# A change to a kernel

A Trainium2 kernel in raw Bass. Each change is traced through the code before it is run; then its result is given, and at the end why.

## The inputs

From the reference program:

~~~python
D_MODEL = 1024
BATCH = 1
SEQ = 128
DEPTH = 2
DEC_BATCH = 1
DEC_SEQ = 128
PAST_LEN = 128
GRID_W = 64
D_CONV = 512
N_HEADS = 8
HEAD_DIM = 64
V_DIM = 2 * HEAD_DIM
ATTN_W = N_HEADS * V_DIM
AXIS_DIM = HEAD_DIM // 2
ROPE_BASE = 10000.0
Q_BLOCK = 128
D_FF = 2816
N_EXPERTS = 8
TOP_K = 2
D_FF_EXPERT = 1408
N_DENSE = (DEPTH + 1) // 2
N_MOE = DEPTH // 2
ALPHA = (2 * DEPTH) ** 0.25
BETA = (8 * DEPTH) ** -0.25
LN_EPS = 1e-5
D_IN = 3 * D_CONV + 3 * ATTN_W + 2 * D_MODEL
IN_SPLITS = [D_CONV, 2 * D_CONV, 3 * D_CONV, 3 * D_CONV + ATTN_W, 3 * D_CONV + 2 * ATTN_W,
             3 * D_CONV + 3 * ATTN_W, 3 * D_CONV + 3 * ATTN_W + D_MODEL]
kernel_name = 'hybrid_diffusion_conv_diffattn_step'
_drawn_inputs = setup_inputs
def setup_inputs(seed: int = 0) -> dict:
    key = jax.random.key(seed)
    ks = iter(jax.random.split(key, 40))
    def nrm(shape, scale):
        return jax.random.normal(next(ks), shape, jnp.float32) * scale
    d = D_MODEL
    return {
        'x_prompt': nrm((BATCH, SEQ, d), 1.0),
        'x_sample': nrm((DEC_BATCH, DEC_SEQ, d), 1.0),
        'cache_k': nrm((DEC_BATCH, DEPTH, N_HEADS, PAST_LEN, V_DIM), 1.0),
        'cache_v': nrm((DEC_BATCH, DEPTH, N_HEADS, PAST_LEN, V_DIM), 1.0),
        'c': nrm((DEC_BATCH, d), 1.0),
        'c_ctx': nrm((d,), 1.0),
        'ln_in_g': 1.0 + nrm((d,), 0.02),
        'ln_in_b': nrm((d,), 0.02),
        'ada_w': nrm((DEPTH, d, 6 * d), 0.5 * d ** -0.5),
        'ada_b': nrm((DEPTH, 6 * d), 0.02),
        'w_in': nrm((DEPTH, d, D_IN), d ** -0.5),
        'conv_w': nrm((DEPTH, 3, D_CONV), 0.5),
        'conv_b': nrm((DEPTH, D_CONV), 0.02),
        'w_conv_out': nrm((DEPTH, D_CONV, d), D_CONV ** -0.5),
        'lam_q1': nrm((DEPTH, HEAD_DIM), 0.1),
        'lam_k1': nrm((DEPTH, HEAD_DIM), 0.1),
        'lam_q2': nrm((DEPTH, HEAD_DIM), 0.1),
        'lam_k2': nrm((DEPTH, HEAD_DIM), 0.1),
        'subln_g': 1.0 + nrm((DEPTH, V_DIM), 0.02),
        'w_attn_out': nrm((DEPTH, ATTN_W, d), ATTN_W ** -0.5),
        'w_out': nrm((DEPTH, d, d), BETA * d ** -0.5),
        'ln1_g': 1.0 + nrm((DEPTH, d), 0.02),
        'ln1_b': nrm((DEPTH, d), 0.02),
        'ln2_g': 1.0 + nrm((DEPTH, d), 0.02),
        'ln2_b': nrm((DEPTH, d), 0.02),
        'ffn_w_gate': nrm((N_DENSE, d, D_FF), d ** -0.5),
        'ffn_w_up': nrm((N_DENSE, d, D_FF), d ** -0.5),
        'ffn_w_down': nrm((N_DENSE, D_FF, d), BETA * D_FF ** -0.5),
        'moe_router': nrm((N_MOE, d, N_EXPERTS), d ** -0.5),
        'moe_w_gate': nrm((N_MOE, N_EXPERTS, d, D_FF_EXPERT), d ** -0.5),
        'moe_w_up': nrm((N_MOE, N_EXPERTS, d, D_FF_EXPERT), d ** -0.5),
        'moe_w_down': nrm((N_MOE, N_EXPERTS, D_FF_EXPERT, d), BETA * D_FF_EXPERT ** -0.5),
    }
def setup_inputs(seed=0):
    import zlib
    import numpy as np
    out = dict(_drawn_inputs(seed))
    spreads = {}
    factors = {'ln_in_b': 2.677,
     'conv_b': 31.312,
     'lam_q1': 7.013,
     'lam_k1': 8.0,
     'lam_q2': 6.765,
     'lam_k2': 8.0,
     'subln_g': 39.687,
     'ln_in_g': 2.774}
    for name, (base, spread) in spreads.items():
        noise = np.random.default_rng([zlib.crc32(name.encode()), seed]).standard_normal(out[name].shape)
        drawn = base * np.exp(spread * noise) if base else spread * noise
        out[name] = __import__('jax').numpy.asarray(drawn.astype(out[name].dtype))
    for name, factor in factors.items():
        out[name] = (out[name] * factor).astype(out[name].dtype)
    return out
~~~

## The kernel

This version passes the check below. Parts that the changes do not touch are left out, as marked.

~~~python
import math
from contextlib import ExitStack
import concourse.bass as bass
from concourse import mybir
F32 = mybir.dt.float32
F32R = mybir.dt.float32r
ALU = mybir.AluOpType
ACT = mybir.ActivationFunctionType
AX_X = mybir.AxisListType.X
P = 128
D = 1024
KD = D // P
T = 128
G = 2
DEPTH = 2
# ... lines 16 to 24 left out
COL = 512
D_IN = 6656
IN_BLOCKS = D_IN // COL
ADA_BLOCKS = 6 * D // COL
QUAD = 4
QUADS = DEPTH * ADA_BLOCKS // QUAD
WIDE = (COL, COL, FF - 2 * COL)
ALPHA = (2 * DEPTH) ** 0.25
EPS = 1e-5
SCALE = HD ** -0.5
SLOTS = 3
# ... lines 36 to 43 left out
B_GB, B_GC, B_U, B_Q, B_K, B_V, B_GCONV, B_GATTN = 0, 1, 2, 3, 5, 7, 9, 11
V_CW, V_CB, V_SG, V_LAYER = 0, 12, 16, 17
V_LN = V_CW + V_LAYER * DEPTH
N_VEC = 5 * DEPTH + 8 + 1
def program(nc, a, out):
    with ExitStack() as ctx:
        def sb(name, shape, dt=F32):
            return ctx.enter_context(nc.sbuf_tensor(name, shape, dt))
        def sem(name):
            return ctx.enter_context(nc.semaphore(name))
# ... lines 54 to 56 left out
        xT_hi = sb("xT_hi", [P, KD, G, T], F32R)
        xT_lo = sb("xT_lo", [P, KD, G, T], F32R)
        hT_hi = sb("hT_hi", [P, KF, G, T], F32R)
        hT_lo = sb("hT_lo", [P, KF, G, T], F32R)
        work = sb("work", [P, IN_BLOCKS, G * COL])
        x = sb("x", [P, G, D])
# ... lines 63 to 65 left out
        ident = sb("ident", [P, P])
        ada_rows = sb("ada_rows", [P, 2, COL])
        pick = sb("pick", [P, G * QUAD])
        cond = sb("cond", [P, G, KD])
        cond_st = sb("cond_st", [P, KD, 32 + G * (QUAD - 1)])
        adaT = sb("adaT", [P, DEPTH, 6, KD, G])
        modA = sb("modA", [P, 2 * DEPTH, KD, G])
        modB = sb("modB", [P, 2 * DEPTH, KD, G])
# ... lines 74 to 85 left out
        sublng = sb("sublng", [P, DEPTH])
# ... lines 87 to 90 left out
        r_raw = sb("r_raw", [P, KD, NE])
        r_hi = sb("r_hi", [P, KD, 66], F32R)
        r_lo = sb("r_lo", [P, KD, 66], F32R)
        iota = sb("iota", [P, NE])
        rt = sb("rt", [P, 8, G, NE])
        rs = sb("rs", [P, 8, G])
        one_hot = sb("one_hot", [P, G, NE])
        before = sb("before", [P, P])
        all_ones = sb("all_ones", [P, P])
        over = sb("over", [P, 5, NE])
        wide = sb("wide", [P, 3, 2 * NE])
        row_f = sb("row_f", [P, 2, G])
        row_no = sb("row_no", [P, 2, G], mybir.dt.uint32)
        plan_f = sb("plan_f", [P, 8])
        plan = sb("plan", [P, 8], mybir.dt.int32)
        pad = sb("pad", [P, G, T + 2])
        cv = sb("cv", [P, G, T])
# ... lines 108 to 113 stand in the diff
        modulated = flat[:, B_Q * 1024:(B_Q + 2) * 1024].rearrange("p (g k t) -> p g k t", g=G, k=KD)
        gate_bc = [[flat[:, b * 1024:(b + 1) * 1024] for b in bs] for bs in ((B_K, B_K + 1), (B_U, B_GATTN + 1))]
        h = flat[:, B_GCONV * 1024:B_GCONV * 1024 + G * FF].rearrange("p (g f) -> p g f", g=G)
        tokens = flat[:, B_K * 1024:(B_K + 2) * 1024].rearrange("p (g d) -> p g d", g=G)
        logits = flat[0:NE, B_GCONV * 1024 + FF + G * T:B_GCONV * 1024 + FF + 2 * G * T]
        x_slot, y_slot = tokens[:, 0, :], tokens[:, 1, :]
        best_y = [flat[:, b * 1024:(b + 2) * 1024].rearrange("p (g d) -> p g d", g=G) for b in (B_Q, B_GCONV)]
        att = flat[:, B_GATTN * 1024:(B_GATTN + 2) * 1024]
        e_buf = att[:, 0:1024].rearrange("p (b s k) -> p b s k", b=2, s=2)
        p_buf = att[:, 1024:1536].rearrange("p (b k) -> p b k", b=2)
        pT_buf = att[:, 1536:2048].rearrange("p (b k) -> p b k", b=2)
        vec_rows, bias_rows, c_rows = (flat[:, 12288 + i * P:12288 + (i + 1) * P] for i in range(3))
        ln_gb = [flat[:, b * 1024:(b + 2) * 1024].rearrange("p (w d) -> p w d", w=2) for b in (B_GCONV, 0, 0, 0, 0)]
        rope_t = flat[:, B_U * 1024:(B_U + 1) * 1024]
        sq = lamv[:, 0:2, :].rearrange("p a d -> p (a d)")
        def blk(b, g):
            return work[:, b, g * COL:(g + 1) * COL]
# ... lines 131 to 148 left out
        raw_in = [[sem(f"raw_in{i}_{u}") for u in range(2)] for i in range(SLOTS)]
        hi_done = sem("hi_done")
        lo_done = sem("lo_done")
        parts_free = sem("parts_free")
        in_out0 = sem("in_out0")
        in_out1 = sem("in_out1")
        ld_vec, ld_x, ld_small, ld_lam = sem("ld_vec"), sem("ld_x"), sem("ld_small"), sem("ld_lam")
        ld_c, ld_cache, ld_ln = sem("ld_c"), sem("ld_cache"), sem("ld_ln")
        stored, kv_kept = sem("stored"), sem("kv_kept")
        ident_ok, const_ok = sem("ident_ok"), sem("const_ok")
        pool_s, dve_s, act_s = sem("pool_s"), sem("dve_s"), sem("act_s")
        c_zero, c_t, silu_ok, cond_zero, ada_sum, ada_out = (
            sem(n) for n in ("c_zero", "c_t", "silu_ok", "cond_zero", "ada_sum", "ada_out"))
        vec_t, vec_ok = sem("vec_t"), sem("vec_ok")
        stats_ok, std_ok, nmr_ok, xhat_ok, x_ok = (sem(n) for n in ("stats_ok", "std_ok", "nmr_ok", "xhat_ok", "x_ok"))
        group_out = sem("group_out")
        ada_cols, ada_kept, coef_ok = sem("ada_cols"), sem("ada_kept"), sem("coef_ok")
        xhat_t, mod_act, mod_dve, mod_hi, mod_ok = (sem(n) for n in ("xhat_t", "mod_act", "mod_dve", "mod_hi", "mod_ok"))
        gcu_ok, conv_t, conv_f, conv_hi, conv_ok = (
            sem(n) for n in ("gcu_ok", "conv_t", "conv_f", "conv_hi", "conv_ok"))
        conv_out = sem("conv_out")
        lam_dot, lam_exp, roped = sem("lam_dot"), sem("lam_exp"), sem("roped")
        j_qk, j_qkT, j_s, j_max, j_exp, j_p, j_pT, j_pTc, j_o, j_oc, j_sq = (
            sem(n) for n in ("j_qk", "j_qkT", "j_s", "j_max", "j_exp", "j_p", "j_pT", "j_pTc", "j_o", "j_oc", "j_sq"))
# ... lines 173 to 179 stand in the diff
        y_ok, y_sent, y_kept, y_gated = (sem(n) for n in ("y_ok", "y_sent", "y_kept", "y_gated"))
        y_in = [[sem(f"y_in{i}_{g}") for g in range(G)] for i in range(2)]
        r_zero, r_parts, r_mm, r_row, r_col, r_max, r_exp = (
            sem(n) for n in ("r_zero", "r_parts", "r_mm", "r_row", "r_col", "r_max", "r_exp"))
        Q_LAYER = (IN_BLOCKS + 5) // SLOTS
        Q_EXPERT = PER_EXPERT // SLOTS
        turn0 = [0, Q_LAYER + DENSE_PARTS * Q_EXPERT]
        N_FIXED = (turn0[1] + Q_LAYER) * SLOTS
        TICKS = PARTS * IN_BLOCKS
        STEP0 = 2 * PARTS + 2
        LATE_GATE = 9
        GCU_AT = PARTS * LATE_GATE
        CONV_AT = [GCU_AT + 1 + 3 * c for c in range(KC)]
        def job_at(tick, behind):
# ... lines 194 to 213 left out
        for l in range(DEPTH):
# ... lines 215 to 224 left out
        RAW0 = DEPTH * ADA_BLOCKS // SLOTS
# ... lines 226 to 231 left out
        FULL = (COL, 4)
        KINDS = [(n, 4) for n in WIDE for _ in range(2)] + [(COL, k1 - k0) for k0, k1 in DOWN]
        def cut(kind, unit):
            n, chunks = kind
# ... lines 236 to 245 left out
        def _(sp):
            def free(i):
                if i >= 2 * SLOTS:
                    kind, n, half = stream[i - 2 * SLOTS]
                    if kind == "ada":
# ... lines 251 to 258 left out
            def rows(w, half, k0, k1):
                return w[k0 * P:k1 * P, half * COL:(half + 1) * COL].rearrange("(k p) n -> p k n", p=P), k1 - k0, COL
            def expert_part(j, half, wg, wu, wd):
                if j < 2 * CHUNKS:
                    return columns((wg, wu)[j % 2], half, j // 2 * COL, WIDE[j // 2])
                return rows(wd, half, *DOWN[j - 2 * CHUNKS])
            def source(kind, n, half):
                if kind == "ada":
                    return columns(a["ada_w"][n // ADA_BLOCKS], half, n % ADA_BLOCKS * COL, COL)
                l = int(n >= turn0[1] * SLOTS)
                r = n - turn0[l] * SLOTS
                if r < IN_BLOCKS:
                    return columns(a["w_in"][l], half, ORDER_IN[r] * COL, COL)
# ... lines 272 to 290 left out
            for i, (kind, n, half) in enumerate(stream):
                free(i)
                r, part, _ = seat(i)
                fill(r, part, *source(kind, n, half))
# ... lines 295 to 318 left out
        def _(pool):
# ... lines 320 to 326 left out
            then(pool.memset(ident[:, :], 0.0))
            then(pool.affine_select(out=ident[:, :], in_=ident[:, :], compare_op=ALU.not_equal, fill=1.0, base=0,
# ... lines 329 to 340 left out
            pool.dma_start(bias_rows[0:DEPTH * 6 * KD, :], a["ada_b"].rearrange("l (n p) -> (l n) p", p=P)).then_inc(ld_vec, 16)
            for l in range(DEPTH):
# ... lines 343 to 347 left out
            for n, (g, b) in enumerate(((a["ln_in_g"], a["ln_in_b"]), (a["ln1_g"][0], a["ln1_b"][0]),
                                        (a["ln2_g"][0], a["ln2_b"][0]), (a["ln1_g"][1], a["ln1_b"][1]))):
                vec(V_LN + n * 16, g, KD)
                vec(V_LN + n * 16 + KD, b, KD)
# ... lines 352 to 360 left out
            def rests(q, s, kind=FULL):
                pool.wait_ge(lo_done, q * (PARTS * SLOTS) + PARTS * s)
                for unit in range(PARTS):
                    at, n = cut(kind, unit)
# ... lines 365 to 370 left out
            def load_ln(n):
                g, b = [(a["ln_in_g"], a["ln_in_b"]), (a["ln1_g"][0], a["ln1_b"][0]), (a["ln2_g"][0], a["ln2_b"][0]),
                        (a["ln1_g"][1], a["ln1_b"][1]), (a["ln2_g"][1], a["ln2_b"][1])][n]
                pool.dma_start(ln_gb[n][:, 0, :], g.unsqueeze(0).to_broadcast([P, D])).then_inc(ld_ln, 16)
                pool.dma_start(ln_gb[n][:, 1, :], b.unsqueeze(0).to_broadcast([P, D])).then_inc(ld_ln, 16)
# ... lines 376 to 382 left out
            for l in range(DEPTH):
                if l:
                    pool.wait_ge(j_sq, JOBS * l)
                for i, name in enumerate(("lam_q1", "lam_k1", "lam_q2", "lam_k2")):
                    pool.dma_start(lamv[:, i, :], a[name][l].unsqueeze(0).to_broadcast([P, HD])).then_inc(ld_lam, 16)
                pool.wait_ge(in_out0, IN_BLOCKS * l + 1)
                if l == 0:
                    load_ln(0)
                pool.dma_start(cache[:, 0], a["cache_k"][0, l].rearrange("h t d -> t h d")).then_inc(ld_cache, 16)
                pool.dma_start(cache[:, 1], a["cache_v"][0, l].rearrange("h t d -> t h d")).then_inc(ld_cache, 16)
                make_x(2 * l)
                pool.wait_ge(in_out0, IN_BLOCKS * l + 6)
                for i, (b0, o) in enumerate(((B_K, out[2]), (B_V, out[3]))):
                    for half in range(2):
                        pool.dma_start(o[0, l, 4 * half:4 * half + 4].rearrange("h t d -> t h d"),
# ... lines 398 to 403 stand in the diff
                    make_x(1)
                    load_ln(2)
                    then(pool.memset(x_slot, 0.0))
                    for i in range(PASSES + 1):
                        pool.dma_start(x_rows[i * P:(i + 1) * P, :], x_slot).then_inc(rows_zero, 16)
                    for p in range(NE, PASSES):
                        pool.dma_start(y_rows[p * P:(p + 1) * P, :], x_slot).then_inc(rows_zero, 16)
                    pool.wait_ge(rows_zero, 16 * (PASSES + 1 + PASSES - NE))
                    rests(turn0[1], 0)
            pool.wait_ge(rows_ok, 1)
            for g in range(G):
                pool.wait_ge(xt_ok, 2 * g + 2)
                for i in range(2):
                    pool.indirect_dma_start(x_rows, bass.IndirectOffsetOnAxis(ap=row_no[:, i, g:g + 1], axis=0),
# ... lines 418 to 425 left out
            for g in range(G):
                pool.wait_ge(x_ok, 2 * DEPTH + g + 1)
                pool.dma_start(out[g][0], x[:, g, :]).then_inc(stored, 16)
            pool.wait_ge(stored, 16 * G)
            pool.wait_ge(kv_kept, 64 * DEPTH)
        @block.scalar
        def _(act):
# ... lines 433 to 437 left out
            def hi(q, s, units=range(PARTS), kind=FULL):
                for unit in units:
                    at, n = cut(kind, unit)
# ... lines 441 to 445 left out
                    nc.scalar.activation(w_hi[:, unit, 0:n], raw[:, r, at:at + n], ACT.Copy).then_inc(hi_done, 1)
# ... lines 447 to 449 left out
            def ln_scale(n, g):
                act.wait_ge(nmr_ok, G * n + g + 1)
                if n % 2 == 1:
                    act.wait_ge(kv_kept, 64 * (n // 2 + 1))
                nc.scalar.activation(xhat[:, g, :], x[:, g, :], ACT.Identity, bias=nmr[:, g:g + 1], scale=rstd[:, g:g + 1])\
                    .then_inc(xhat_ok, 1)
            def modulate(n, g):
# ... lines 457 to 463 left out
                nc.scalar.activation(xT_hi[:, :, g, :], modulated[:, g, :, :], ACT.Copy).then_inc(mod_hi, 1)
            def to_next(n, q):
                hi(q, 0, (0, 1))
                ln_std(n, 0)
                ln_scale(n, 0)
                hi(q, 0, (2,))
                act.wait_ge(coef_ok, n + 1)
                modulate(n, 0)
                hi(q, 0, (3,))
                ln_std(n, 1)
                ln_scale(n, 1)
                modulate(n, 1)
            def ada_copy(i):
                act.wait_ge(ada_sum, 2 * QUAD * (i + 1))
# ... lines 478 to 488 stand in the diff
                    ahead = j < PER_EXPERT - 1 or not last
                    if ahead:
                        hi(nq, ns, (0, 1), n)
                    if j in (2, 4, 6):
                        c = j // 2 - 1
                        k0, k1 = DOWN[c]
                        act.wait_ge(hT_t, ec * CHUNKS + (c + 1))
                        for g in range(G):
                            ins = nc.scalar.activation(hT_hi[:, k0:k1, g, :],
                                                       bank[2 + g][:, 0:(k1 - k0) * T].rearrange("p (k t) -> p k t", t=T),
                                                       ACT.Copy)
                        ins.then_inc(hT_hi_ok, 1)
                    if ahead:
                        hi(nq, ns, (2, 3), n)
                    if j in (0, 2, 4):
                        n = WIDE[j // 2]
                        multiplied(act, q + j // SLOTS, j % SLOTS)
                        for g in range(G):
                            ins = nc.scalar.activation(h[:, g, j // 2 * COL:j // 2 * COL + n], bank[g][:, 0:n], ACT.Silu)
                        ins.then_inc(g_silu, 1)
            def gathered(p):
                for i in range(2):
                    act.wait_ge(gx_t, p + 1)
                    nc.scalar.activation(xT_hi[:, 4 * i:4 * i + 4, 0, :], four(bank[i]), ACT.Copy).then_inc(gx_hi, 1)
            def one_pass(q, p, last):
                for j in range(PER_EXPERT):
                    nq, ns, n = q + (j + 1) // SLOTS, (j + 1) % SLOTS, (KINDS + [FULL])[j + 1]
                    ahead = j < PER_EXPERT - 1 or not last
                    if j in (3, 5, 7):
# ... lines 518 to 520 left out
                        nc.scalar.activation(hT_hi[:, k0:k1, 0, :], bank[4 + c % 2][:, 0:(k1 - k0) * T].rearrange("p (k t) -> p k t", t=T),
                                             ACT.Copy).then_inc(hT_hi_ok, 1)
# ... lines 523 to 526 left out
                    if j == 8:
                        act.wait_ge(y_sent, p * 16 + 16)
                        multiplied(act, q + j // SLOTS, j % SLOTS, 1)
                        nc.scalar.activation(y_slot[:, 0:COL], bank[6][:, :], ACT.Copy).then_inc(y_ok, 1)
                    if ahead:
                        hi(nq, ns, (2, 3), n)
                    if j == 8:
                        multiplied(act, q + j // SLOTS, j % SLOTS)
                        nc.scalar.activation(y_slot[:, COL:2 * COL], bank[7][:, :], ACT.Copy).then_inc(y_ok, 1)
                    if j in (0, 2, 4):
                        c, n = j // 2, WIDE[j // 2]
                        multiplied(act, q + j // SLOTS, j % SLOTS)
                        nc.scalar.activation(h[:, 0, c * COL:c * COL + n], bank[c % 2][:, 0:n], ACT.Silu).then_inc(g_silu, 1)
            act.wait_ge(c_zero, 1)
            act.dma_start(c_rows[0:KD, :], a["c_ctx"].rearrange("(n p) -> n p", p=P)).then_inc(ld_c, 16)
            act.dma_start(c_rows[KD:2 * KD, :], a["c"][0].rearrange("(n p) -> n p", p=P)).then_inc(ld_c, 16)
            act.wait_ge(c_t, 1)
            nc.scalar.activation(cond[:, :, :], bank[7][:, 0:2 * KD].rearrange("p (g k) -> p g k", g=G), ACT.Silu).then_inc(silu_ok, 1)
# ... lines 545 to 547 left out
            nc.scalar.activation(cond_st[:, :, at:at + G], cond[:, :, :].rearrange("p g k -> p k g"), ACT.Copy).then_inc(silu_ok, 1)
# ... lines 549 to 556 left out
            nc.scalar.activation(r_hi[:, :, 0:NE], r_raw[:, :, :], ACT.Copy).then_inc(r_parts, 1)
            for l in range(DEPTH):
# ... lines 559 to 564 left out
                def evacuated(pos):
                    b, banks = ORDER_IN[pos], in_banks(pos)
                    multiplied(act, *slot(l, pos))
                    if b < B_GCONV:
                        if b == B_V:
                            act.wait_ge(x_ok, 2 * l + 1)
                        nc.scalar.activation(blk(b, 0), banks[0][:, :], ACT.Copy).then_inc(in_out0, 1)
# ... lines 572 to 574 left out
                def conv_part(c):
                    act.wait_ge(conv_f, KC * l + c + 1)
                    nc.scalar.activation(hT_hi[:, c, :, :], conv_res(c), ACT.Copy).then_inc(conv_hi, 1)
                def qk_kept(j):
# ... lines 579 to 582 left out
                    nc.scalar.activation(qkT[:, j % 2, 0:n], bank[QK][:, 0:n], ACT.Copy).then_inc(j_qkT, 1)
# ... lines 584 to 602 left out
                def heads_turned(some):
                    for i in some:
                        act.wait_ge(oT_t, 4 * l + i + 1)
                        k0 = 4 - 4 * (i // 2)
                        nc.scalar.activation(hT_hi[:, k0:k0 + 4, i % 2, :], four(bank[i]), ACT.Copy,
                                             scale=sublng[:, l:l + 1]).then_inc(oT_hi, 1)
                def merged_turned(l, some):
                    for i in some:
                        act.wait_ge(m_t, 4 * l + i + 1)
                        nc.scalar.activation(xT_hi[:, 4 * (i // 2):4 * (i // 2) + 4, i % 2, :], four(bank[i]), ACT.Copy)\
# ... lines 613 to 625 left out
                    if job_at(tick, 1) is not None:
                        exponentials(job_at(tick, 1))
                    if job_at(tick, 5) is not None:
                        squares(job_at(tick, 5))
                    if tick == STEP0 + 2 * JOBS:
                        evacuated(LATE_GATE)
                    if conv_at(tick - 2) is not None:
                        conv_part(conv_at(tick - 2))
                    if tick == STEP0 + 2 * JOBS + 4:
                        for half in range(2):
                            heads_std(half)
                q0 = turn0[l] + IN_BLOCKS // SLOTS
                hi(q0, 2, (0, 1))
                heads_turned((0, 1))
# ... lines 640 to 654 stand in the diff
                    for e in range(DENSE_PARTS):
                        expert(q0 + e * Q_EXPERT, e, e + 1 == DENSE_PARTS)
                    nc.scalar.activation(sd[:, G:G + 1], eps_c[:, 0:1], ACT.Sqrt)
                    to_next(2, turn0[1])
                else:
                    act.wait_ge(r_max, 1)
                    for g in range(G):
                        ins = nc.scalar.activation(rt[:, 1, g, :], rt[:, 0, g, :], ACT.Exp, bias=rs[:, 0, g:g + 1],
                                                   accum_out=rs[:, 1, g:g + 1])
                    ins.then_inc(r_exp, 1)
                    for i in range(4):
                        act.wait_ge(xt_t, i + 1)
                        nc.scalar.activation(tokens[:, i // 2, i % 2 * COL:(i % 2 + 1) * COL], bank[4 + i][:, :], ACT.Copy)\
                            .then_inc(xt_ok, 1)
# ... lines 669 to 675 left out
                    for g in range(G):
                        act.wait_ge(y_in[0][g], 16)
                        nc.scalar.activation(best_y[0][:, g, :], best_y[0][:, g, :], ACT.Copy, scale=rs[:, 3, g:g + 1]).then_inc(y_gated, 1)
# ... lines 679 to 682 left out
        def _(dve):
# ... lines 684 to 689 left out
            def lo(q, s, units=range(PARTS), kind=FULL):
                for unit in units:
                    at, n = cut(kind, unit)
# ... lines 693 to 697 left out
            def statistics(g):
                for half in range(2):
                    ins = V.bn_stats(st[:, g, half, :], x[:, g, half * COL:(half + 1) * COL])
# ... lines 701 to 708 left out
                dve.wait_ge(lo_done, q * (PARTS * SLOTS) + (PARTS * s + PARTS))
            def layer_norm(n):
                for g in range(G):
                    statistics(g)
                for g in range(G):
                    scales(n, g)
            def modulate(n, g):
                dve.wait_ge(xhat_t, G * n + g + 1)
                for k in range(4, KD):
                    ins = V.tensor_scalar(modulated[:, g, k, :], bank[4 * g + 1][:, (k - 4) * T:(k - 3) * T],
                                          modA[:, n, k, g:g + 1], modB[:, n, k, g:g + 1], ALU.mult, ALU.add)
                ins.then_inc(mod_dve, 1)
            def modulated_rests(n, g):
                dve.wait_ge(mod_hi, G * n + g + 1)
# ... lines 723 to 729 stand in the diff
                def add(g):
                    then(V.scalar_tensor_tensor(out=x[:, g, :], in0=x[:, g, :], scalar=ALPHA, in1=gate_bc[n % 2][g],
                                                op0=ALU.mult, op1=ALU.add))
                dve.wait_ge(group_out, 2 * n + 1)
                gated(0, 0)
                dve.wait_ge(group_out, 2 * n + 2)
                then(gated(0, 1))
                dve.wait_ge(x_ok, n + 1)
                add(0)
                statistics(0)
                multiplied(dve, q, 2, 1)
                gated(1, 0)
                scales(n + 1, 0)
                multiplied(dve, q, 2)
# ... lines 744 to 751 left out
            def expert(q, ec, last):
                for j in range(PER_EXPERT):
# ... lines 754 to 768 left out
                    if j in (1, 3, 5):
# ... lines 770 to 772 left out
                        for g in range(G):
                            hc = h[:, g, c * COL:c * COL + n]
                            ins = V.tensor_tensor(hc, hc, bank[2 + g][:, 0:n], ALU.mult)
                        ins.then_inc(h_ok, 1)
            def route():
                E = lambda i: rt[:, i, :, :]
                B = lambda i: rs[:, i, :].unsqueeze(2).to_broadcast([P, G, NE])
# ... lines 780 to 788 left out
                far = iota[:, :].unsqueeze(1).to_broadcast([P, G, NE])
# ... lines 790 to 805 left out
            def places():
# ... lines 807 to 819 left out
                then(V.tensor_tensor(E(3), E(3), off.unsqueeze(1).to_broadcast([P, G, NE]), ALU.mult))
                then(V.scalar_tensor_tensor(out=E(3), in0=iota[:, :].unsqueeze(1).to_broadcast([P, G, NE]), scalar=float(P), in1=E(3),
# ... lines 822 to 843 left out
            def one_pass(q, p, last):
                for j in range(PER_EXPERT):
# ... lines 846 to 848 left out
                        c = (j - 3) // 2
                        k0, k1 = DOWN[c]
                        dve.wait_ge(hT_hi_ok, (p + DENSE_PARTS) * CHUNKS + (c + 1))
                        V.tensor_tensor(hT_lo[:, k0:k1, 0, :], bank[4 + c % 2][:, 0:(k1 - k0) * T].rearrange("p (k t) -> p k t", t=T),
                                        hT_hi[:, k0:k1, 0, :].bitcast(F32), ALU.subtract).then_inc(hT_ok, 1)
                    if ahead:
                        lo(nq, ns, (0, 1), n)
                    if j == 7 and not last:
                        gathered(p + 1)
                    if ahead:
                        lo(nq, ns, (2, 3), n)
                    if j in (1, 3, 5):
                        c, n = j // 2, WIDE[j // 2]
                        multiplied(dve, q + j // SLOTS, j % SLOTS)
                        dve.wait_ge(g_silu, (p + DENSE_PARTS) * CHUNKS + (c + 1))
# ... lines 864 to 870 stand in the diff
                    dve.wait_ge(y_gated, g + 1)
                    then(V.scalar_tensor_tensor(out=best_y[0][:, g, :], in0=best_y[1][:, g, :], scalar=rs[:, 4, g:g + 1],
                                                in1=best_y[0][:, g, :], op0=ALU.mult, op1=ALU.add))
                    then(V.tensor_tensor(gate_bc[n % 2][g], gate_bc[n % 2][g], best_y[0][:, g, :], ALU.mult))
                    then(V.scalar_tensor_tensor(out=x[:, g, :], in0=x[:, g, :], scalar=ALPHA, in1=gate_bc[n % 2][g],
                                                op0=ALU.mult, op1=ALU.add))
                    statistics(g)
                    scales(n + 1, g)
            def rotated(b):
                v = blk(b, 1).rearrange("p (m c h i) -> p m c h i", c=2, h=2, i=16)
                x1, x2 = v[:, :, :, 0, :], v[:, :, :, 1, :]
                t4 = [rope_t[:, i * 256:(i + 1) * 256].rearrange("p (m c i) -> p m c i", c=2, i=16) for i in range(4)]
                cos = rope[:, 0, :].rearrange("p (c i) -> p c i", c=2).unsqueeze(1).to_broadcast([P, 8, 2, 16])
                sin = rope[:, 1, :].rearrange("p (c i) -> p c i", c=2).unsqueeze(1).to_broadcast([P, 8, 2, 16])
                return x1, x2, t4, cos, sin
# ... lines 886 to 899 left out
            def ada_keep(i, cols):
                v = 2 * (i % 3)
                bias = biasT[:, 16 * i:16 * (i + 1)].rearrange("p (b c) -> p b c", b=QUAD).unsqueeze(3).to_broadcast([P, QUAD, 4, G])
                then(V.tensor_tensor(adaT[:, i // 3, v:v + 2, :, :].rearrange("p v (h c) g -> p (v h) c g", h=2),
                                     cols.rearrange("p (c b g) -> p b c g", b=QUAD, g=G), bias, ALU.add))
# ... lines 905 to 912 left out
            def coefficients(n):
                l, i, ln = n // 2, n % 2, V_LN + n * 2 * KD
                ln_g = vecT[:, ln:ln + KD].unsqueeze(2).to_broadcast([P, KD, G])
                ln_b = vecT[:, ln + KD:ln + 2 * KD].unsqueeze(2).to_broadcast([P, KD, G])
                V.scalar_tensor_tensor(out=modA[:, n], in0=adaT[:, l, 3 * i + 1], scalar=1.0, in1=ln_g, op0=ALU.add, op1=ALU.mult)
                then(V.scalar_tensor_tensor(out=modB[:, n], in0=adaT[:, l, 3 * i + 1], scalar=1.0, in1=ln_b, op0=ALU.add,
                                            op1=ALU.mult))
                then(V.tensor_tensor(modB[:, n], modB[:, n], adaT[:, l, 3 * i], ALU.add))
                dve.sem_inc(coef_ok, 1)
            coefficients(0)
            for l in range(DEPTH):
                q0 = turn0[l]
                if l == 0:
# ... lines 926 to 929 left out
                    for i in range(DEPTH):
# ... lines 931 to 968 left out
                def heads_scaled(half):
# ... lines 970 to 973 left out
                    V.tensor_tensor(o, o, ors[:, at].unsqueeze(2).to_broadcast([P, 8, VD]), ALU.mult).then_inc(on_ok, 1)
# ... lines 975 to 1095 left out
            dve.wait_ge(ld_ln, 32 * (2 * DEPTH + 1))
            for g in range(G):
                dve.wait_ge(xhat_ok, G * 2 * DEPTH + g + 1)
                then(V.tensor_tensor(x[:, g, :], xhat[:, g, :], ln_gb[2 * DEPTH][:, 0, :], ALU.mult))
                V.tensor_tensor(x[:, g, :], x[:, g, :], ln_gb[2 * DEPTH][:, 1, :], ALU.add).then_inc(x_ok, 1)
        @block.tensor
        def _(pe):
# ... lines 1103 to 1110 left out
            def first_block(q, outs, n, norm):
                for g, o in enumerate(outs):
                    pe.wait_ge(mod_ok, G * norm + g + 1)
                    for unit in range(PARTS):
# ... lines 1115 to 1118 left out
                        for k in range(2):
                            kk = 2 * unit + k
                            ins = mm3(o, xT_hi[:, kk, g, :], xT_lo[:, kk, g, :], part(w_hi, unit, k, n),
                                      part(w_lo, unit, k, n), kk == 0, kk == KD - 1)
                        if g == G - 1:
                            ins.then_inc(parts_free, 1)
            def columns(q, s, units, outs, n):
                for unit in units:
                    unit_ready(q, s, unit)
                    for k in range(2):
                        kk = 2 * unit + k
                        for g, o in enumerate(outs):
                            ins = mm3(o, xT_hi[:, kk, g, :], xT_lo[:, kk, g, :], part(w_hi, unit, k, n),
                                      part(w_lo, unit, k, n), kk == 0, kk == KD - 1)
                    ins.then_inc(parts_free, 1)
            def rows(q, s, outs, lhs_hi, lhs_lo, k0, k1, start, stop):
                first = cut((1, k1 - k0), 0)[1]
                for unit in range(PARTS):
                    unit_ready(q, s, unit)
                    c0, c1 = (k0, k0 + first) if unit % 2 == 0 else (k0 + first, k1)
                    for k in range(c0, c1):
                        for g, o in enumerate(outs):
                            ins = mm3(o[unit // 2][:, :], lhs_hi[:, k, g, :], lhs_lo[:, k, g, :],
                                      part(w_hi, unit, k - c0, COL), part(w_lo, unit, k - c0, COL),
# ... lines 1143 to 1148 left out
            def rows_by_group(q, s, lhs_hi, lhs_lo, k0, k1):
                first = cut((1, k1 - k0), 0)[1]
                for g in range(G):
                    for unit in range(PARTS):
# ... lines 1153 to 1155 left out
                        for k in range(c0, c1):
                            ins = mm3(ACC[g][unit // 2][:, :], lhs_hi[:, k, g, :], lhs_lo[:, k, g, :],
                                      part(w_hi, unit, k - c0, COL), part(w_lo, unit, k - c0, COL), False, k == k1 - 1)
                        if g == G - 1:
                            ins.then_inc(parts_free, 1)
                        elif unit % 2 == 1:
                            ins.then_inc(group_out, 1)
            def transpose_xhat(n, g):
                pe.wait_ge(xhat_ok, G * n + g + 1)
                for k in range(KD):
                    ins = pe.transpose(bank[4 * g + k // 4][:, (k % 4) * T:(k % 4 + 1) * T],
                                       xhat[:, g, k * P:(k + 1) * P], ident[:, :])
                ins.then_inc(xhat_t, 1)
            idle_hi, idle_lo = (w[:, :, :].rearrange("p k e -> p (k e)") for w in (r_hi, r_lo))
# ... lines 1170 to 1183 stand in the diff
                    pe.wait_ge(h_ok, ec * CHUNKS + (c + 1))
                    for g in range(G):
                        for k in range(k0, k1):
                            ins = pe.transpose(bank[2 + g][:, (k - k0) * T:(k - k0 + 1) * T], h[:, g, k * P:(k + 1) * P],
                                               ident[:, :])
                    ins.then_inc(hT_t, 1)
                for j in range(2 * CHUNKS):
                    jq, js, c = q + j // SLOTS, j % SLOTS, j // 2
                    n = WIDE[c]
                    if j % 2 == 0:
                        if c:
                            pe.wait_ge(g_silu, ec * CHUNKS + c)
                        outs = [bank[g][:, 0:n] for g in range(G)]
                        if j == 0 and norm is not None:
# ... lines 1198 to 1218 left out
            def gather(p):
                pe.wait_ge(x_in, p * 16 + 16)
                for k in range(KD):
                    ins = pe.transpose(bank[k // 4][:, (k % 4) * T:(k % 4 + 1) * T], x_slot[:, k * P:(k + 1) * P], ident[:, :])
                ins.then_inc(gx_t, 1)
            def one_pass(q, p, first, last):
                hc = (p + DENSE_PARTS) * CHUNKS
                def transpose_h(c):
                    k0, k1 = DOWN[c]
                    pe.wait_ge(h_ok, hc + (c + 1))
                    for k in range(k0, k1):
                        ins = pe.transpose(bank[4 + c % 2][:, (k - k0) * T:(k - k0 + 1) * T], h[:, 0, k * P:(k + 1) * P], ident[:, :])
# ... lines 1231 to 1259 left out
            pe.transpose(bank[7][:, 0:P], c_rows, ident[:, :]).then_inc(c_t, 1)
            pe.wait_ge(silu_ok, 2)
            def ada_half(h):
# ... lines 1263 to 1268 left out
                for j in range(4):
                    c0 = 2 * seat_half * UNIT + j * COL
                    ins = pe.matmul(bank[ADA][32 * j:32 * j + 32, :], cond_st[:, 4 * half + j, at:at + 32], raw[:, r, c0:c0 + COL],
                                    start=v == 0 and half == 0, stop=v == QUAD - 1 and half == 1)
                ins.then_inc(ada_sum, 1)
            def ada_turn(i, cols):
                pe.wait_ge(ada_out, i + 1)
                n = G * QUAD
                for c in range(4):
                    ins = pe.matmul(cols[:, c * n:(c + 1) * n], ada_rows[:, i % 2, c * P:(c + 1) * P], pick[:, :], start=True, stop=True)
# ... lines 1279 to 1282 left out
            pe.transpose(bank[6][:, 0:P], vec_rows, ident[:, :])
            pe.transpose(bank[6][:, P:2 * P], bias_rows, ident[:, :]).then_inc(vec_t, 1)
# ... lines 1285 to 1289 left out
            for l in range(DEPTH):
# ... lines 1291 to 1295 left out
                def conv_transposes(c):
# ... lines 1297 to 1301 left out
                    for i, b in enumerate((B_GB, B_GC)):
                        for g in range(G):
                            ins = pe.transpose(bank[ADA][:, (2 * i + g) * T:(2 * i + g + 1) * T],
                                               work[:, b, g * COL + c * P:g * COL + (c + 1) * P], ident[:, :])
                    ins.then_inc(conv_t, 1)
                def qk_turned(j):
# ... lines 1308 to 1316 left out
                    pe.transpose(o[:, 0:T], head(B_Q, j), ident[:, :])
                    ins = pe.transpose(o[:, T:2 * T], head(B_K, j), ident[:, :])
                    if keys(j) > T:
                        ins = pe.transpose(o[:, 2 * T:3 * T], cache[:, 0, head_of(j), :], ident[:, :])
# ... lines 1321 to 1328 left out
                def p_turned(j):
# ... lines 1330 to 1332 left out
                    for k in range(keys(j) // T):
                        ins = pe.transpose(bank[PO][:, k * T:(k + 1) * T], p_buf[:, j % 2, k * T:(k + 1) * T], ident[:, :])
# ... lines 1335 to 1345 left out
                for pos in range(IN_BLOCKS):
# ... lines 1347 to 1351 left out
                    if pos == 0:
                        first_block(turn0[l], outs, COL, 2 * l)
                        continue
                    for unit in range(PARTS):
# ... lines 1356 to 1366 left out
                        columns(*slot(l, pos), (unit,), outs, COL)
                        if job_at(tick, 0) is not None:
                            if quad_turned(l, tick) is not None:
                                pe.wait_ge(ada_kept, quad_turned(l, tick) + 1)
                            scored(job_at(tick, 0))
                        if half_at(l, tick) is not None:
                            ada_half(half_at(l, tick))
                        if conv_at(tick) is not None:
                            conv_transposes(conv_at(tick))
                q0 = turn0[l] + IN_BLOCKS // SLOTS
                def turn_heads(some):
                    for i in some:
                        pe.wait_ge(on_ok, 2 * l + i // 2 + 1)
                        for k in range(4):
                            ins = pe.transpose(bank[i][:, k * T:(k + 1) * T], head(B_Q, 4 * i + k), ident[:, :])
                        ins.then_inc(oT_t, 1)
# ... lines 1383 to 1389 stand in the diff
                        ins.then_inc(m_t, 1)
                pe.wait_ge(in_out0, IN_BLOCKS * (l + 1) - 1)
                pe.wait_ge(in_out1, IN_BLOCKS * (l + 1) - 1)
                pe.wait_ge(conv_ok, KC * (l + 1))
                pe.wait_ge(j_oc, JOBS * (l + 1))
                for unit in rows(q0, 1, ACC, hT_hi, hT_lo, 0, 4, True, True):
                    if unit == 1:
                        pe.wait_ge(in_out0, IN_BLOCKS * (l + 1))
                        pe.wait_ge(in_out1, IN_BLOCKS * (l + 1))
                        turn_heads((0, 1))
                turn_heads((2, 3))
                pe.wait_ge(oT_ok, 4 * l + 2)
                pe.wait_ge(conv_out, 2 * l + 1)
                for unit in rows(q0, 2, ACC, hT_hi, hT_lo, 4, 8, True, False):
# ... lines 1404 to 1410 stand in the diff
                pe.wait_ge(m_ok, 4 * l + 2)
                for unit in rows(q0 + 1, 1, ACC, xT_hi, xT_lo, 0, 4, True, False):
# ... lines 1413 to 1422 stand in the diff
                idle_products(IDLE_BEHIND)
                if l:
                    transpose_xhat(2 * l + 1, 1)
                if l == 0:
                    for e in range(DENSE_PARTS):
                        expert(q0 + e * Q_EXPERT, e, e == 0, e == DENSE_PARTS - 1, None if e else 1)
                else:
                    pe.wait_ge(r_parts, 2)
                    pe.wait_ge(mod_ok, G * 4)
                    for k in range(KD):
                        x_hi, x_lo = (w[:, k, :, :].rearrange("p g t -> p (g t)") for w in (xT_hi, xT_lo))
                        pe.matmul(bank[2][0:66, 0:G * T], r_hi[:, k, :], x_hi, start=k == 0, stop=False)
                        pe.matmul(bank[2][0:66, 0:G * T], r_lo[:, k, :], x_hi, start=False, stop=False)
                        ins = pe.matmul(bank[2][0:66, 0:G * T], r_hi[:, k, :], x_lo, start=False, stop=k == KD - 1)
                    ins.then_inc(r_mm, 1)
                    pe.wait_ge(r_row, 1)
                    for g in range(G):
                        ins = pe.matmul(bank[3][:, g * NE:(g + 1) * NE], logits[:, g * T:(g + 1) * T], ident[0:NE, 0:NE],
                                        start=True, stop=True)
                    ins.then_inc(r_col, 1)
                    for g in range(G):
                        for k in range(KD):
                            ins = pe.transpose(bank[4 + 2 * g + k // 4][:, (k % 4) * T:(k % 4 + 1) * T], modulated[:, g, k, :],
                                               ident[:, :])
# ... lines 1447 to 1465 left out
_OUTS = [(1, T, D), (1, T, D), (1, DEPTH, HEADS, T, VD), (1, DEPTH, HEADS, T, VD)]
def rope_table():
# ... lines 1468 to 1471 left out
    col = np.tile(np.arange(64, dtype=f), T // 64)[:, None] * inv
    ang = np.concatenate([row, col], axis=1).astype(np.float64)
    return np.stack([np.cos(ang), np.sin(ang)], axis=1).astype(f)
def kernel(**inputs):
# ... lines 1476 to 1480 left out
    for name, value in [(n, inputs[n]) for n in _INS] + [("rope", rope_table())]:
        v = np.ascontiguousarray(value)
        arrays[f"in_{name}"] = v
        args[name] = nc.dram_tensor(f"in_{name}", v.shape, mybir.dt.from_np(v.dtype), kind="ExternalInput").ap()
    outs = [nc.dram_tensor(f"out_{i}", s, F32, kind="ExternalOutput").ap() for i, s in enumerate(_OUTS)]
# ... lines 1486 to 1488 left out
~~~

## The check

Each version is built for the chip and then run in the instruction-level simulator with its race detector on. The run must end, and the outputs must be finite and agree with the reference within bounds. A version can fail by a data race, a semaphore race, a deadlock, NaN or inf, wrong values, a read of memory that it has not written, or a refusal by the build. The simulator fills memory that was never written with NaN and refuses most reads of bytes that still belong to an earlier tile.

## Change 1, to the kernel above

~~~diff
--- before.py
+++ after.py
@@ -108,6 +108,7 @@
         qkT = sb("qkT", [P, 2, 3 * T])
         bank = [ctx.enter_context(nc.psum_tensor(f"bank{i}", [P, COL], F32)) for i in range(8)]
         x_rows = nc.dram_tensor("x_rows", [(PASSES + 1) * P, D], F32, kind="Internal").ap()
+        gate_rows = nc.dram_tensor("gate_rows", [2 * DEPTH, G, D], F32, kind="Internal").ap()
         y_rows = nc.dram_tensor("y_rows", [PASSES * P, D], F32, kind="Internal").ap()
         flat = work[:, :, :].rearrange("p b n -> p (b n)")
         xhat = flat[:, B_V * 1024:(B_V + 2) * 1024].rearrange("p (g d) -> p g d", g=G)
@@ -173,7 +174,7 @@
         j_s0 = sem("j_s0")
         osd_ok, on_ok, oT_t, oT_hi, oT_ok = (sem(n) for n in ("osd_ok", "on_ok", "oT_t", "oT_hi", "oT_ok"))
         merged, m_t, m_hi, m_ok = (sem(n) for n in ("merged", "m_t", "m_hi", "m_ok"))
-        bc_mm, bc_ok = sem("bc_mm"), sem("bc_ok")
+        gate_t, gate_row, gate_kept, gate_in = sem("gate_t"), sem("gate_row"), sem("gate_kept"), sem("gate_in")
         g_silu, h_ok, hT_t, hT_hi_ok, hT_ok = (sem(n) for n in ("g_silu", "h_ok", "hT_t", "hT_hi_ok", "hT_ok"))
         xt_t, xt_ok, mask_ok, pos_mm, plan_ok, rows_ok = (sem(n) for n in ("xt_t", "xt_ok", "mask_ok", "pos_mm", "plan_ok", "rows_ok"))
         rows_zero, x_sent, x_in, gx_t, gx_hi, gx_ok = (sem(n) for n in ("rows_zero", "x_sent", "x_in", "gx_t", "gx_hi", "gx_ok"))
@@ -398,6 +399,14 @@
                                        blk(b0 + half, 0).rearrange("p (h d) -> p h d", h=4)).then_inc(kv_kept, 16)
                 pool.wait_ge(conv_t, KC * (l + 1))
                 load_ln(2 * l + 1)
+                for n in (2 * l, 2 * l + 1):
+                    pool.wait_ge(gate_row, n + 1)
+                    if n == 2 * l:
+                        pool.wait_ge(kv_kept, 64 * (l + 1))
+                    pool.dma_start(gate_rows[n].rearrange("g (k d) -> (g k) d", d=P), ada_rows[0:G * KD, n % 2, 0:P]).then_inc(gate_kept, 16)
+                    pool.wait_ge(gate_kept, 16 * (n + 1))
+                    for g in range(G):
+                        pool.dma_start(gate_bc[n % 2][g], gate_rows[n, g:g + 1, :].to_broadcast([P, D])).then_inc(gate_in, 16)
                 rests(turn0[l] + Q_LAYER, 0)
                 if l == 0:
                     pool.wait_ge(h_ok, 1)
@@ -478,11 +487,9 @@
                 if i >= 2:
                     act.wait_ge(ada_kept, i - 1)
                 nc.scalar.activation(ada_rows[:, i % 2, :], bank[ADA][:, :], ACT.Copy).then_inc(ada_out, 1)
-            def gate_broadcast(n):
-                for i in range(4):
-                    act.wait_ge(bc_mm, 4 * n + i + 1)
-                    nc.scalar.activation(gate_bc[n % 2][i // 2][:, (i % 2) * COL:(i % 2 + 1) * COL], bank[i][:, :], ACT.Copy)\
-                        .then_inc(bc_ok, 1)
+            def gate_in_rows(n):
+                act.wait_ge(gate_t, n + 1)
+                nc.scalar.activation(ada_rows[0:G * KD, n % 2, 0:P], bank[0][0:G * KD, 0:P], ACT.Copy).then_inc(gate_row, 1)
             def expert(q, ec, last):
                 for j in range(PER_EXPERT):
                     nq, ns, n = q + (j + 1) // SLOTS, (j + 1) % SLOTS, (KINDS + [FULL])[j + 1]
@@ -640,15 +647,14 @@
                 hi(q0, 2, (2, 3))
                 heads_turned((2, 3))
                 hi(q0 + 1, 0)
-                act.wait_ge(kv_kept, 64 * (l + 1))
-                gate_broadcast(2 * l)
+                gate_in_rows(2 * l)
                 hi(q0 + 1, 1, (0, 1, 2))
                 merged_turned(l, (0, 1))
                 hi(q0 + 1, 1, (3,))
                 hi(q0 + 1, 2, (0, 1))
                 merged_turned(l, (2, 3))
                 hi(q0 + 1, 2, (2, 3))
-                gate_broadcast(2 * l + 1)
+                gate_in_rows(2 * l + 1)
                 q0 += 2
                 to_next(2 * l + 1, q0)
                 if l == 0:
@@ -723,7 +729,7 @@
                 V.tensor_tensor(xT_lo[:, :, g, :], modulated[:, g, :, :], xT_hi[:, :, g, :].bitcast(F32), ALU.subtract)\
                     .then_inc(mod_ok, 1)
             def residual_norm(n, q):
-                dve.wait_ge(bc_ok, 4 * (n + 1))
+                dve.wait_ge(gate_in, 16 * G * (n + 1))
                 def gated(g, half):
                     bc = gate_bc[n % 2][g][:, half * COL:(half + 1) * COL]
                     return V.tensor_tensor(bc, bank[4 + 2 * g + half][:, :], bc, ALU.mult)
@@ -864,7 +870,7 @@
                         hc = h[:, 0, c * COL:c * COL + n]
                         V.tensor_tensor(hc, hc, bank[2 + c % 2][:, 0:n], ALU.mult).then_inc(h_ok, 1)
             def expert_residual_norm(n):
-                dve.wait_ge(bc_ok, 4 * (n + 1))
+                dve.wait_ge(gate_in, 16 * G * (n + 1))
                 dve.wait_ge(x_ok, n + 1)
                 for g in range(G):
                     dve.wait_ge(y_in[1][g], 16)
@@ -1170,14 +1176,10 @@
             def idle_products(n):
                 for i in range(n):
                     pe.matmul(bank[2][:, :], idle_lo[:, 0:P], idle_hi[:, 0:COL], start=i == 0, stop=i == n - 1)
-            def gate_broadcast(n):
+            def gate_turned(n):
                 pe.wait_ge(ada_kept, (4, 4, 6, 6)[n])
-                for i in range(4):
-                    for k in range(4):
-                        col = adaT[:, n // 2, 2 + 3 * (n % 2), 4 * (i % 2) + k, i // 2:i // 2 + 1]
-                        ins = pe.matmul(bank[i][:, k * P:(k + 1) * P], col.to_broadcast([P, T]), ident[:, :],
-                                        start=True, stop=True)
-                    ins.then_inc(bc_mm, 1)
+                cols = adaT[:, n // 2, 2 + 3 * (n % 2), :, :].rearrange("p k g -> p g k")
+                pe.matmul(bank[0][0:G * KD, 0:P], cols, ident[:, :], start=True, stop=True).then_inc(gate_t, 1)
             def expert(q, ec, start, last, norm):
                 def transpose_h(c):
                     k0, k1 = DOWN[c]
@@ -1383,7 +1385,8 @@
                 def turn_merged(some):
                     for i in some:
                         pe.wait_ge(merged, 2 * l + i // 2 + 1)
-                        pe.wait_ge(bc_ok, 8 * l + i + 1)
+                        if i == 0:
+                            pe.wait_ge(gate_row, 2 * l + 1)
                         for k in range(4):
                             ins = pe.transpose(bank[i][:, k * T:(k + 1) * T],
                                                work[:, B_GCONV + i // 2, (i % 2) * COL + k * P:(i % 2) * COL + (k + 1) * P], ident[:, :])
@@ -1404,7 +1407,7 @@
                     if unit == 1:
                         pe.wait_ge(conv_out, 2 * l + 2)
                 pe.wait_ge(oT_ok, 4 * l + 4)
-                gate_broadcast(2 * l)
+                gate_turned(2 * l)
                 for unit in rows(q0 + 1, 0, ACC, hT_hi, hT_lo, 0, 4, False, True):
                     if unit == 2:
                         turn_merged((0, 1))
@@ -1413,10 +1416,10 @@
                     if unit == 1:
                         turn_merged((2, 3))
                 pe.wait_ge(m_ok, 4 * l + 4)
-                gate_broadcast(2 * l + 1)
+                gate_turned(2 * l + 1)
                 rows_by_group(q0 + 1, 2, xT_hi, xT_lo, 4, 8)
                 q0 += 2
-                pe.wait_ge(bc_ok, 4 * (2 * l + 2))
+                pe.wait_ge(gate_row, 2 * l + 2)
                 pe.wait_ge(r_parts, 2)
                 idle_products(IDLE_BEFORE)
                 transpose_xhat(2 * l + 1, 0)
~~~

### Trace

1. The hunks in order:
 - New DRAM tensor `gate_rows` [4, 2, 1024].
 - `bc_mm`, `bc_ok` give way to `gate_t`, `gate_row`, `gate_kept`, `gate_in`.
 - Pool, per layer and for n = 2l, 2l+1: waits on `gate_row`, DMAs `ada_rows[0:16, n % 2, 0:128]` to `gate_rows[n]`, waits on `gate_kept`, then issues two broadcast DMAs into `gate_bc[n % 2][g]` on `gate_in`.
 - ACT: `gate_in_rows(n)` copies bank 0, partitions 0 to 15, into `ada_rows`. Its `kv_kept` wait before the gate copy is removed.
 - DVE: both residual functions wait for `gate_in` at 32(n+1).
 - PE: one matmul into bank 0 replaces sixteen into banks 0 to 3. `turn_merged` waits on `gate_row` for i = 0 only, and `gate_row` 2l+2 precedes the idle products.

2. Are the matmul operands and values right? `cols` is adaT [P, 8, 2] viewed as "p g k", so 16 stationary columns against the 128x128 identity. The output `bank[0][0:16, 0:128]` has row 8g+k holding chunk k of group g. The old code put chunk 4(i%2)+k of group i//2 at column (i%2)·512+k·128, the same layout. `gate_rows[n].rearrange("g (k d) -> (g k) d")` puts row 8g+k at offset 1024g+128k, which also agrees. Both operands are F32 in SBUF, the output is F32 in one bank and starts at partition 0. Legal and exact in layout.

3. Is bank 0 free each time? `gate_turned(2l)` follows `oT_ok` 4l+4, the last reads of banks 0 to 3 by ACT and DVE. `turn_merged` i = 0 waits for `gate_row` 2l+1, after ACT's read of bank 0. For i = 1, 2, 3 the banks are no longer touched by the gate code, and `oT_ok` 4l+4 covers them. `gate_turned(2l+1)` follows `m_ok` 4l+4. Later expert writes to bank 0 follow `gate_row` 2l+2. No bank conflict.

4. Does reuse of `ada_rows` collide with the ada quads? For n = 0, ACT writes parity 0 after `gate_t` 1. PE issues that matmul after earlier `ada_turn` matmuls, and the Trainium skill's TensorE page says matmuls start and complete in program order, so their reads are over. The n = 0 DMA read ends at `gate_kept` 16. Pool then issues the gate loads, and DVE cannot finish residual 0 without `gate_in`. A layer 1 ada copy comes after ACT's use of normalisation results from DVE, behind both residuals of layer 0. If a quad was copied in layer 0's projection instead, it is before the gate. The exact quad schedule is left out, but the printed chain orders either placement. The n = 2 write of parity 0 is behind the same chain.

5. Are the `gate_bc` destinations free? `gate_bc[0]` is blocks 5 and 6. Their output stores are held by Pool's `kv_kept` 64(l+1), which replaces ACT's removed wait, and PE's head reads precede `gate_t`. `gate_bc[1]` is blocks 2 and 12; `gate_row` 2l+2 is behind `m_ok` 4l+4 and `conv_ok`, hence behind the merge and convolution. `h` spans flat 9216 to 12031, below block 12 at 12288. ACT's xhat write over the V blocks keeps its own `kv_kept` wait for odd n in `ln_scale`. These writes have owners that are done.

6. Can Pool's new waits close a cycle? Pool stands before `rests(turn0[l] + Q_LAYER, 0)` waiting for `gate_row` 2l+1 and 2l+2. Q_LAYER is 6, so that call serves q0+2, the first part of the expert. `gate_row` 2l+2 needs slots q0+1 and earlier, plus `m_ok`. Nothing printed on that path needs the later `rests`. DVE waits for `gate_in` only after the merge work that `gate_row` 2l+2 needs. No deadlock is visible.

7. `gate_kept`: n = 0 adds 16, Pool waits 16; n = 1 adds 16, Pool waits 32; the last wait is 64. Only one such DMA is outstanding at any time, and the write to DRAM has landed before the broadcasts read it. Exact.

8. `gate_in`: can increments other than those meant satisfy the DVE wait? For n = 0 Pool issues A0 (g = 0) and A1 (g = 1), each +16, into blocks 5 and 6. It then waits `gate_row` 2, sends `gate_rows[1]`, waits `gate_kept` 32, and issues B0 and B1, each +16 on the same `gate_in`. `residual_norm(0)` waits for 32, meaning A0 and A1. Pool has no wait on `gate_in` between the sets.

9. Does another engine hold set B until A has landed or DVE has passed its wait? `gate_row` 2 comes from ACT after `gate_t` 2 and the `merged_turned` copies. PE issues `gate_turned(1)` after `m_ok` 4, which DVE raises while splitting the merged rows. The residual that consumes `gate_in` 32 then needs `group_out` 1 and 2, which `rows_by_group` raises after `gate_turned(1)` on PE. So DVE's merge work precedes the gate wait, and neither ACT nor PE waits for the residual before producing `gate_row` 2. No path from completion of A0 or A1, or from DVE's wait, leads to B0 or B1.

10. Does the shared Pool queue order them? The Trainium skill's DMA page says that issue from one engine does not order DMA completions, and that two in-flight DMAs on one semaphore let a lower wait pass on the later one's increments; it asks for one semaphore per in-flight slot. Here 16 from A0 and 16 from B0 make 32 while A1 still writes `gate_bc[0][1]`. The kernel elsewhere separates such streams: `y_in[i][g]` and `raw_in` per slot and half.

11. Layer 1 repeats this: the wait for 96 in `residual_norm(2)` should mean the n = 2 pair, but the n = 3 pair can supply part of it. Between layers the count is safe, because `residual_norm(1)` waits for 64, all increments issued so far, and layer 1's gates come later. The final wait for 128 is a full total.

12. Weighing: operands, banks, `ada_rows`, destinations and Pool's place in the order all close. The fault is that `gate_in` 32 can be met by different DMA increments, with the read of `gate_bc[0]` as its consequence. In time the n = 1 pair normally trails by a DRAM round trip, so values would probably be right, and the race detector should report the semaphore first. The remaining doubt is whether it credits one queue with ordered completion. The forecast is a semaphore race.

Verdict before the run: it fails with a semaphore race (chance of passing: 22 in 100).

### Result

The version was refused by the build.

~~~text
AssertionError: matmul: the stationary operand (lhsT) lowers to [[192, 128], [1, 2], [2, 8]], which must be a [K, M] pattern with exactly one free dimension (got 3 dims including the partition dim); slice or rearrange lhsT so its free dims merge (the compiler back end: "RHS AP can only have one free dimension")
  line 1489, in kernel: program(nc, args, outs)
  line 1107, in program: @block.tensor
  line 1410, in _: gate_turned(2 * l)
  line 1182, in gate_turned: pe.matmul(bank[0][0:G * KD, 0:P], cols, ident[:, :], start=True, stop=True).then_inc(gate_t, 1)
~~~

## Trying a fix

The build's message says that the `lhsT` of `gate_turned(2 * l)` lowers to two free dims, `[1, 2]` and `[2, 8]`, where a stationary operand may have one. `adaT` is `[P, DEPTH, 6, KD, G]`: after its two indices `k` steps 2 and `g` steps 1. The change's `"p k g -> p g k"` puts `g` outside, so the dims cannot merge. Step 2 called it legal.

In memory order they merge into 16 adjacent columns, and row 2k+g of bank 0 then holds chunk k of group g. A repair that keeps this memory order must carry it to `gate_bc`. Splitting the SBUF rows in the store would step partitions in a later dim, which the Trainium skill's DMA page forbids. Hence `gate_rows` keeps the rows as stored, and each load picks its group in DRAM. The other printed matmul stationaries have one free dim.

~~~diff
--- before.py
+++ after.py
@@ -109,5 +109,5 @@
         bank = [ctx.enter_context(nc.psum_tensor(f"bank{i}", [P, COL], F32)) for i in range(8)]
         x_rows = nc.dram_tensor("x_rows", [(PASSES + 1) * P, D], F32, kind="Internal").ap()
-        gate_rows = nc.dram_tensor("gate_rows", [2 * DEPTH, G, D], F32, kind="Internal").ap()
+        gate_rows = nc.dram_tensor("gate_rows", [2 * DEPTH, KD, G, P], F32, kind="Internal").ap()
         y_rows = nc.dram_tensor("y_rows", [PASSES * P, D], F32, kind="Internal").ap()
         flat = work[:, :, :].rearrange("p b n -> p (b n)")
@@ -404,8 +404,9 @@
                     if n == 2 * l:
                         pool.wait_ge(kv_kept, 64 * (l + 1))
-                    pool.dma_start(gate_rows[n].rearrange("g (k d) -> (g k) d", d=P), ada_rows[0:G * KD, n % 2, 0:P]).then_inc(gate_kept, 16)
+                    pool.dma_start(gate_rows[n].rearrange("k g d -> (k g) d"), ada_rows[0:G * KD, n % 2, 0:P]).then_inc(gate_kept, 16)
                     pool.wait_ge(gate_kept, 16 * (n + 1))
                     for g in range(G):
-                        pool.dma_start(gate_bc[n % 2][g], gate_rows[n, g:g + 1, :].to_broadcast([P, D])).then_inc(gate_in, 16)
+                        pool.dma_start(gate_bc[n % 2][g].rearrange("p (k d) -> p k d", d=P),
+                                       gate_rows[n, :, g, :].unsqueeze(0).to_broadcast([P, KD, P])).then_inc(gate_in, 16)
                 rests(turn0[l] + Q_LAYER, 0)
                 if l == 0:
@@ -1179,5 +1180,5 @@
             def gate_turned(n):
                 pe.wait_ge(ada_kept, (4, 4, 6, 6)[n])
-                cols = adaT[:, n // 2, 2 + 3 * (n % 2), :, :].rearrange("p k g -> p g k")
+                cols = adaT[:, n // 2, 2 + 3 * (n % 2), :, :].rearrange("p k g -> p (k g)")
                 pe.matmul(bank[0][0:G * KD, 0:P], cols, ident[:, :], start=True, stop=True).then_inc(gate_t, 1)
             def expert(q, ec, start, last, norm):
~~~

The stationary operand becomes one run of 16 columns, the store stays 16 rows of 128, and each load reads chunks k of its group at a step of 256 elements, so `gate_bc` receives the intended layout. Semaphore totals are unchanged. The refusal hid the fault of steps 8 to 11: `gate_in` at 32 can be reached by increments of the n = 1 loads. That is left in place, and a semaphore race is the likelier outcome. Chance of passing: 22 in 100.

The patched version passed the check.

The build accepts the one-run operand, and the values agree with the reference, so the store and loads carry the new row order. The patch cures the fault for the check; it was not run on a chip. No hunk ran alone. The patch gives up each load's unbroken 1024-element DRAM row for eight runs of 128. Copying the columns into group order before the matmul is another, untried place. The forecast that "a semaphore race is the likelier outcome" was wrong here: none was reported.

## Why change 1 failed

The rule that a stationary operand has exactly one free dimension comes from the message, which quotes the compiler back end. Two free dims with nonzero steps merge when the outer step equals the inner step times the inner count. Before the change the stationary operand was a single column of `adaT` under `to_broadcast([P, T])`, which has one free dim.

On a chip. The build refuses this version, so no program exists and nothing reaches a chip.

The trace in hindsight. Step 2 went wrong. For legality it checked dtype, memory, bank and start partition, and did not write out the steps of the transposed view. Step 12's "operands" among the things that "all close" repeats the error.

Steps 8 to 11 argue towards a semaphore race on `gate_in`, step 12 forecasts it, and the forecast of the try kept it as "the likelier outcome". The refused build never tested it. The patched version leaves those increments and waits as they were, and the race detector did not report them, so as a forecast of this check it was wrong too.

Step 9's "No path from completion of A0 or A1" leaves out Pool's own wait for `gate_kept` 32, which stands between the two sets. Pool issues the DMA that raises it after A0 and A1. For a DMA issued from GpSimd all 16 engines post the increment, and each increment lands only after every earlier write from its engine. By that account A0 and A1 have landed before B0 is issued. An increment that a `wait_ge` did not count is safe when it is ordered after those that the `wait_ge` counted, so the sharing of one semaphore does not show a race here. By the same account these fall too: step 10's "make 32 while A1 still writes", step 11's claim that the n = 3 pair can supply part of the count, step 12's "The fault is that `gate_in` 32 can be met by different DMA increments", and the try's "The refusal hid the fault of steps 8 to 11". The simulator pass alone does not settle it for the chip.

To carry over. When a change feeds a view with several free dims to a matmul as its stationary operand, write out the step and count of each free dim and check that they merge into one, that is, for nonzero steps, that each outer step equals inner step times inner count.
